# A change to a kernel

A Trainium2 kernel in raw Bass. Each change is traced through the code before it is run; then its result is given, and at the end why.

## The inputs

From the reference program:

~~~python
D_MODEL = 1024
BATCH = 1
SEQ = 512
DEPTH = 2
GRID_W = 64
CTX_LEN = 256
D_MIX = D_MODEL
BRANCH_W = D_MIX // 2
A_HEADS = 8
A_QK = BRANCH_W // (2 * A_HEADS)
A_V = 2 * A_QK
CONV_W = 3
C_HEADS = 8
C_HEAD_DIM = BRANCH_W // C_HEADS
NA_KH = 8
NA_KW = 16
D_GROUPS = 8
D_GROUP_W = BRANCH_W // D_GROUPS
Q_BLOCK = 128
ROPE_BASE = 10000.0
EPS = 1e-6
N_EVEN = (DEPTH + 1) // 2
N_ODD = DEPTH // 2
EVEN_IN = 8 * BRANCH_W
ODD_IN = 6 * BRANCH_W
N_MIXERS = 2
N_ATTN_LAYERS = (DEPTH + 1) // 2
N_SGU_LAYERS = DEPTH // 2
N_HEADS = 16
N_KV_HEADS = 4
HEAD_DIM = 64
Q_PER_KV = N_HEADS // N_KV_HEADS
WINDOW = 128
BLOCK = 128
Q_DIM = N_HEADS * HEAD_DIM
KV_DIM = N_KV_HEADS * HEAD_DIM
QKV_DIM = Q_DIM + 2 * KV_DIM
ALIBI_MAX_BIAS = 8.0
CHUNK = 128
SGU_HALF = 3 * D_MODEL
N_SGU_GROUPS = 8
SGU_GROUP_DIM = SGU_HALF // N_SGU_GROUPS
D_FF = 2816
CONV_WIDTH = 3
_drawn_inputs = setup_inputs
def setup_inputs(seed=0):
    out = dict(first_inputs(seed))
    for name, value in second_inputs(seed + 1).items():
        if name != "x":
            out[name + "_2"] = value
    return out
def setup_inputs(seed=0):
    import zlib
    import numpy as np
    out = dict(_drawn_inputs(seed))
    spreads = {}
    factors = {'lam_a': 8.0,
     'rpb_c': 6.061,
     'sgu_ln_g_2': 4.099,
     'sgu_ln_b_2': 8.0,
     'sgu_b_s_2': 2.931,
     'ffn_conv_b_2': 3.935}
    for name, (base, spread) in spreads.items():
        noise = np.random.default_rng([zlib.crc32(name.encode()), seed]).standard_normal(out[name].shape)
        drawn = base * np.exp(spread * noise) if base else spread * noise
        out[name] = __import__('jax').numpy.asarray(drawn.astype(out[name].dtype))
    for name, factor in factors.items():
        out[name] = (out[name] * factor).astype(out[name].dtype)
    return out
~~~

## The kernel

This version passes the check below. Parts that the changes do not touch are left out, as marked.

~~~python
import math
from contextlib import ExitStack
import numpy as np
import concourse.bass as bass
from concourse import mybir
from concourse.alu_op_type import AluOpType as ALU
ACT = mybir.ActivationFunctionType
AX = mybir.AxisListType.X
F32 = mybir.dt.float32
F32R = mybir.dt.float32r
ds = bass.ds
P = 128
D = 1024
KT = D // P
TX, TC = 512, 256
TA = TX + TC
WORK = 32768
RING = 3
# ... lines 19 to 52 left out
def build_kernel(nc, dram, out):
    with ExitStack() as ctx:
        def sem(name):
            return ctx.enter_context(nc.semaphore(name))
# ... lines 57 to 61 left out
        whi = sb("whi", [P, RING, 2048])
        ring_at = (nc.sbuf_base + 31) // 32 * 32
        raw = sb("raw", [P, RING, 2048])
        wlo = nc.alloc_sbuf_tensor_at("wlo", [P, RING, 2048], F32, offset=ring_at)
# ... lines 66 to 92 left out
        ps = ctx.enter_context(nc.psum_tensor("ps", [P, 8, 512], F32))
# ... lines 94 to 123 left out
        o1hi, o1lo = parts("o1hi", 0, [KT, TX]), parts("o1lo", 4096, [KT, TX])
# ... lines 125 to 146 left out
        acc = temp[:, 2 * TA:3 * TA]
# ... lines 148 to 153 left out
        raw_loaded = [sem(f"raw_loaded{i}") for i in range(RING)]
        split_done = sem("split_done")
        panel_done = sem("panel_done")
        params_in, consts_in, x_in, out_done = sem("params_in"), sem("consts_in"), sem("x_in"), sem("out_done")
        dve_order, act_order = sem("dve_order"), sem("act_order")
        mod_rows, mod_cols = sem("mod_rows"), sem("mod_cols")
        wide_done = sem("wide_tile_done")
        cond_ready = sem("cond_ready")
        mod_ready = sem("mod_ready")
# ... lines 163 to 171 stand in the diff
        n_rt = sem("norm_root")
        n_tile = sem("norm_tile_summed")
        c_sq, c_acc, c_mm, c_rt = (sem(n) for n in ("ctx_squares", "ctx_added", "ctx_summed", "ctx_root"))
        c_full = sem("ctx_pre1_full")
# ... lines 176 to 182 stand in the diff
                                                              "gate_b_made", "b_made"))
        rot_mm, rot_done = sem("rotated"), sem("rope_done")
        mod_in, mod1_in, mod_used, late_in = ([sem(f"mod_in{i}") for i in range(6)], sem("mod1_in"),
                                                sem("mod_used"), sem("late_in"))
        ea = {k: sem(f"even_{k}") for k in ("scores", "negmax", "exp", "probs", "transposed",
                                            "bank_shared", "copied", "pv", "out", "hi", "lo", "sq", "sums", "var", "root",
                                            "inverse", "spread", "normed", "mixed", "lam", "lam_exp")}
        oa = {k: sem(f"odd_{k}") for k in ("scores", "negmax", "exp", "transposed", "bank_shared",
                                           "copied", "copied_dve", "pv", "out", "hi", "lo", "bias_in", "bias",
                                           "inverse", "spread", "normed", "mixed_hi", "mixed_d", "mixed")}
        o_free = sem("odd_free")
        fo = {k: sem(f"fourier_{k}") for k in ("const", "folded", "half", "copied", "full", "out")}
        y_free = {k: sem(f"{k}_free") for k in ("out0", "out1", "wo", "ffn0_out", "sgu_out", "ffn1_out")}
        v_free, kdup = sem("v_copied"), sem("k_doubled")
        alibi_ready, dist_in = sem("alibi_ready"), sem("dist_in")
        swa_even = sem("swa_even_heads")
        sa = {k: sem(f"swa_{k}") for k in ("scores", "negmax", "exp", "probs", "transposed",
                                           "copied", "pv", "out", "hi", "lo", "mixed")}
        ff = {k: sem(f"ffn_{k}") for k in ("scaled", "tap", "taps", "gelu", "gated")}
        q_scaled, u_scaled = sem("qk_scaled"), sem("sgu_u_scaled")
        sg = {k: sem(f"sgu_{k}") for k in ("v", "moments", "root", "normed", "gelu", "gated",
# ... lines 204 to 216 left out
        def _(sp):
# ... lines 218 to 221 left out
            def load(phase, k, n):
                if n >= RING:
                    sp.wait_ge(panel_done, n - RING + 1)
                sp.dma_start(raw[:, n % RING, 0:WIDTH_OF[n]], dram[phase][k, :, :])\
                    .then_inc(raw_loaded[n % RING], 16)
# ... lines 227 to 236 stand in the diff
            sp.dma_start(small[:], dram["dft64"]).then_inc(consts_in, 16)
            sp.dma_start(mask64[:], dram["mask64"]).then_inc(consts_in, 16)
            for e in range(2, 16):
                load("even", e, e)
# ... lines 241 to 248 left out
            for phase, count, width in PHASES[1:]:
# ... lines 250 to 268 left out
        def _(pe):
# ... lines 270 to 277 left out
            def x_part(n, bank, j, kt, hi, lo, first, last):
                return mm3(ps[:, bank, :], w(n, 0, kt, at=j * P), w(n, 1, kt, at=j * P),
                           hi[:, kt, 0:TX], lo[:, kt, 0:TX], first, last)
# ... lines 281 to 283 left out
            def feature_panel(n, banks, cbank, hi, lo, kts=range(KT), between=None):
                pe.wait_ge(split_done, n + 1)
                for j in range(2):
                    if j and between is not None:
                        between()
                    for i, kt in enumerate(kts):
                        last = x_part(n, banks[j], j, kt, hi, lo, i == 0, i == KT - 1)
                        if cbank is not None:
                            last = ctx_part(n, cbank, j, kt, hi, lo, i == 0, i == KT - 1)
                last.then_inc(panel_done, 1)
            def paced_panel(n, banks, cbank, hi, lo, parts_made, kts=range(KT)):
                pe.wait_ge(split_done, n + 1)
# ... lines 296 to 304 left out
                last.then_inc(panel_done, 1)
            def paced_pair(n, hi, lo, parts_made):
                pe.wait_ge(split_done, n + 2)
                for kt in range(KT):
                    pe.wait_ge(parts_made, kt + 1)
                    for i in range(2):
                        for j in range(2):
                            last = x_part(n + i, 2 * i + j, j, kt, hi, lo, kt == 0, kt == KT - 1)
                        if kt == KT - 1:
                            last.then_inc(panel_done, 1)
# ... lines 315 to 321 left out
            def token_panel(n, bank, tiles, hi, lo):
                pe.wait_ge(split_done, n + 1)
# ... lines 324 to 326 left out
                last.then_inc(panel_done, 1)
# ... lines 328 to 338 left out
            def wide_second_half(n, banks, hi, lo):
                pe.wait_ge(split_done, n + 1)
# ... lines 341 to 344 left out
                last.then_inc(panel_done, 1)
            def mod_panel(layer, k):
                if layer == 0:
                    pe.wait_ge(mod_in[k // 2], 16)
                    panel = mod_w[k // 6][:, k % 6, :]
                else:
                    pe.wait_ge(mod1_in, 16 * (k + 1))
                    panel = mraw[:, :]
                if k + 12 * layer:
                    pe.wait_ge(mod_rows, 12 * layer + k)
                for half in range(2):
                    for g in range(4):
                        kt = 4 * half + g
                        last = pe.matmul(mod_bank(layer, k)[32 * g:32 * g + 32, :], cs[:, kt, :],
                                         panel[:, kt * 256:(kt + 1) * 256], start=half == 0, stop=half == 1)
                last.then_inc(mod_used, 1)
# ... lines 361 to 367 left out
            def column_sums(tile, tiles, first, last):
                for t in tiles:
# ... lines 370 to 375 stand in the diff
                    last = column_sums(sq[kt % 2], tiles, kt == 0, kt == KT - 1)
# ... lines 377 to 387 stand in the diff
                    o = rx[:, t * P:(t + 1) * P] if t < 4 else rc[:, (t - 4) * P:(t - 3) * P]
                    last = pe.matmul(o, root[:, t:t + 1].broadcast_to([P, P]), ident, start=True, stop=True)
                last.then_inc(n_mm, 1)
            def ctx_sums(i):
                pe.wait_ge(c_acc, ADDS * (i + 1))
                column_sums(acc, range(4, 6), True, False)
                pe.wait_ge(c_sq, KT * (i + 1))
                column_sums(sq[1], range(4, 6), False, True).then_inc(c_mm, 1)
# ... lines 396 to 400 left out
                last.then_inc(c_mm, 1)
            def transposed(o, in_):
# ... lines 403 to 416 stand in the diff
                if e in (6, 7, 8, 9):
                    pe.wait_ge(e_free, e - 1)
                elif e >= 10:
                    pe.wait_ge((zed, b_free)[s], (e - 8) // 2)
                elif e in (2, 3):
                    pe.wait_ge(e_free, e - 1)
                if e == 4:
                    pe.wait_ge(split_done, e + 1)
# ... lines 425 to 428 left out
                    last.then_inc(panel_done, 1)
# ... lines 430 to 487 left out
            def even_pv(p, half):
                hp, t, _ = EVEN_UNITS[2 * p]
                kts = (range(3 * half, 3 * half + 3), range(4 + half, 5 + half))[t >= 4]
# ... lines 491 to 536 left out
            def head_spread(t):
# ... lines 538 to 543 left out
                last.then_inc(ea["spread"], 1)
            p0 = FIRST["out0"]
            kts0 = (4, 5, 6, 7, 0, 1, 2, 3)
            def out0_pair(i):
                kt = kts0[i]
                if i == 0:
                    pe.wait_ge(split_done, p0 + 2)
                    pe.wait_ge(ea["exp"], 96)
                pe.wait_ge(ea["mixed"], i + 1)
                for k in range(2):
# ... lines 554 to 557 left out
                    if i == KT - 1:
                        last.then_inc(panel_done, 1)
# ... lines 560 to 569 left out
            def out_projection(phase, norm, hi, lo, parts_made, kts=range(KT)):
                p0 = FIRST[phase]
                for k in range(4):
                    s = k % 2
                    if k >= 2:
                        pe.wait_ge(y_free[phase], k - 1)
# ... lines 576 to 583 stand in the diff
            feature_panel(p0 + 2, (0, 1), 4, h1hi, h1lo, kts0)
            pe.wait_ge(y_free["out0"], 2)
            pe.wait_ge(n_sq, KT * NORM["post0"] + 4)
            pe.wait_ge(c_sq, 4)
            pe.wait_ge(split_done, p0 + 4)
            for j in range(2):
                for i, kt in enumerate(kts0):
                    last = x_part(p0 + 3, 2 + j, j, kt, h1hi, h1lo, i == 0, i == KT - 1)
# ... lines 592 to 598 stand in the diff
            spread("post0", range(4))
            ctx_sums(0)
            sums_by_tile("pre1", range(4))
            spread("pre1", range(4))
            p0 = FIRST["odd"]
            paced_pair(p0, h1hi, h1lo, n_ok["pre1"])
            ctx_spread(0)
            feature_panel(p0 + 2, (4, 5), None, h1hi, h1lo)
            pe.wait_ge(o_free, 1)
            feature_panel(p0 + 3, (0, 1), None, h1hi, h1lo)
            ctx_sums(1)
            pe.wait_ge(o_free, 2)
            feature_panel(p0 + 4, (2, 3), None, h1hi, h1lo, between=lambda: ctx_spread(1))
# ... lines 612 to 614 left out
            pe.wait_ge(c_ok["pre1"], KT)
# ... lines 616 to 618 left out
            pe.wait_ge(split_done, p0 + 9)
# ... lines 620 to 623 left out
            last.then_inc(panel_done, 1)
# ... lines 625 to 628 left out
            for t in range(2):
                for f in range(4):
# ... lines 631 to 635 left out
                    if f % 2:
                        last.then_inc(fo["half"], 1)
# ... lines 638 to 641 left out
            last.then_inc(fo["half"], 1)
# ... lines 643 to 708 left out
            def odd_spread(hp):
# ... lines 710 to 716 left out
                last.then_inc(oa["spread"], 1)
# ... lines 718 to 735 left out
            kts1 = (4, 5, 6, 7, 0, 1, 2, 3)
            pe.wait_ge(split_done, p0 + 2)
            pe.wait_ge(oa["exp"], 32)
            pe.wait_ge(oa["copied_dve"], 16)
            for i, kt in enumerate(kts1):
# ... lines 741 to 744 left out
                for k in range(2):
                    for j in range(2):
                        last = x_part(p0 + k, 3 + 2 * k + j, j, kt, o1hi, o1lo, i == 0, i == KT - 1)
                    if i == KT - 1:
                        last.then_inc(panel_done, 1)
            pe.wait_ge(oa["normed"], 4)
# ... lines 751 to 763 stand in the diff
                s = k % 3
                pe.wait_ge(q_scaled, k - 2)
                feature_panel(p0 + k, (2 * s, 2 * s + 1), None, h2hi, h2lo)
# ... lines 767 to 793 left out
            for u in range(16):
# ... lines 795 to 803 left out
                last.then_inc(sa["transposed"], 1)
                if u:
# ... lines 806 to 817 stand in the diff
                    b = 2 * (n % 3)
                    pe.wait_ge(ff["scaled"], layer * FT + n - 2)
                    feature_panel(p0 + n, (b, b + 1), None, h2hi, h2lo)
                pe.wait_ge(ff["scaled"], layer * FT + FT)
                long_out(f"ffn{layer}_out", f"ffnpost{layer}", FT // 2, ff["gated"], layer * FT)
            def long_out(phase, norm, kts, gated, made=0):
                p0 = FIRST[phase]
                for t in range(KT):
                    if t >= 4:
                        pe.wait_ge(y_free[phase], t - 3)
                        pe.wait_ge(n_sq, KT * NORM[norm] + t - 3)
                    for half in range(2):
                        n = p0 + 2 * t + half
# ... lines 831 to 842 stand in the diff
            for kt in range(KT):
                if kt % 4 == 0:
                    pe.wait_ge(split_done, p0 + kt // 4 + 1)
                pe.wait_ge(n_ok["mixpre1"], kt + 1)
                for t in range(4):
# ... lines 848 to 854 stand in the diff
            spread("mixpre1", range(4))
            wide_tile(p0 + 2, 0, 6, 2, h2hi, h2lo)
            pe.wait_ge(rx_copied, 3)
            wide_tile(p0 + 2, 0, 7, 3, h2hi, h2lo).then_inc(panel_done, 1)
            wide_second_half(p0 + 3, range(4, 8), h2hi, h2lo)
            for g in range(2, 6):
                base = 4 * (g % 2)
                pe.wait_ge(split_done, p0 + 2 * g + 1)
# ... lines 863 to 865 left out
                last.then_inc(panel_done, 1)
# ... lines 867 to 894 left out
        def _(act):
# ... lines 896 to 900 left out
            def tell(ins, done, value):
                ins.then_inc(done, 1)
                act.wait_ge(done, value)
            def copy(o, in_, func=ACT.Identity, **kw):
                return act.activation(o, in_, func, **kw)
            def square(key, kt, src, **kw):
                if key in BY_TILE:
# ... lines 908 to 914 stand in the diff
            def ctx_square(i, kt, src):
                if kt >= 2:
                    act.wait_ge(c_acc, ADDS * i + max(1, kt - 2))
                elif i:
                    act.wait_ge(c_mm, 1)
                copy(sq[kt % 2][:, TX:TA], src, ACT.Square).then_inc(c_sq, 1)
            def norm_root(key, tiles=range(4)):
                act.wait_ge(n_mm, 2 * NORM[key] + 1)
                tell(copy(root[:, tiles[0]:tiles[-1] + 1], sums[:, tiles[0]:tiles[-1] + 1], ACT.Sqrt, bias=eps[:, 0:1],
                          scale=1.0 / D), n_rt, 2 * NORM[key] + 1)
# ... lines 925 to 927 left out
            def hi_parts(key, hi, layer, ctx_too):
                for kt in range(KT):
                    full = sq[kt % 2]
                    act.wait_ge(n_full[key], (2 if ctx_too else 1) * (kt + 1))
# ... lines 932 to 937 stand in the diff
                    copy(h2hi[:, kt, :], x[:, kt, :], scale=gain(kt)).then_inc(n_hi[key], 1)
                    square(key, kt, x[:, kt, :])
                norm_root(key)
            def root_copy(key, count):
                act.wait_ge(n_mm, 2 * NORM[key] + 2)
# ... lines 943 to 953 left out
                 ACT.Silu).then_inc(cond_ready, 1)
            act.wait_ge(x_in, 32)
# ... lines 956 to 967 stand in the diff
                step(copy(co, ps[:, 4 + s, :].rearrange("p (j n) -> p j n", j=2), func, scale=scale))
                return copy(o, ps[:, 2 * s:2 * s + 2, :], func, scale=scale)
            for e in range(8):
# ... lines 971 to 973 left out
                if e == 5:
                    for t in range(6):
                        if t < 5:
                            act.wait_ge(wide_done, t + 1)
                        else:
                            act.wait_ge(panel_done, e + 1)
# ... lines 980 to 995 left out
            def even_hi(hp):
                slot, at = ESTK[hp // 2], hp % 2 * TA
                copy(whi[:, slot, at:at + TA].bitcast(F32R), eq[:, hp, :]).then_inc(ea["hi"], 1)
                copy(wlo[:, slot, at:at + TA].bitcast(F32R), ek[:, hp, :]).then_inc(ea["hi"], 1)
            for j in range(4):
                e = 8 + 2 * j
                act.wait_ge(panel_done, e + 1)
# ... lines 1003 to 1008 left out
                act.wait_ge(panel_done, e + 2)
# ... lines 1010 to 1031 left out
            def even_copy(u, late):
                kts = (range(4), range(4, 6))[late]
# ... lines 1034 to 1047 left out
            for u, (hp, t, a) in enumerate(EVEN_UNITS):
# ... lines 1049 to 1061 left out
                elif (t, a) == (5, 0):
# ... lines 1063 to 1067 left out
            act.wait_ge(ea["var"], 1)
            tell(copy(stat[:, 32:80], stat[:, 32:80], ACT.Sqrt, scale=1.0 / 64), ea["root"], 1)
            def out_copy(phase, norm, dst, bias=None, banks=(0, 2, 0, 2)):
# ... lines 1071 to 1078 stand in the diff
                        step(copy(dst[:, 2 * k, 0:TX], ps[:, b, :], bias=par(bias, 2 * k)))
                        last = copy(dst[:, 2 * k + 1, 0:TX], ps[:, b + 1, :], bias=par(bias, 2 * k + 1))
                    else:
                        last = copy(dst[:, 2 * k:2 * k + 2, 0:TX], ps[:, b:b + 2, :])
                    last.then_inc(y_free[phase], 1)
                norm_root(norm)
            for k in range(4):
                n, s = FIRST["out0"] + k, k % 2
                if k < 3:
                    act.wait_ge(panel_done, n + 1)
# ... lines 1089 to 1092 left out
                if k == 3:
                    copy(y1[:, 6:8, 0:TX], ps[:, 2:4, :]).then_inc(y_free["out0"], 1)
                    norm_root("post0")
                    act.wait_ge(panel_done, n + 1)
# ... lines 1097 to 1102 left out
            for kt in range(KT):
                act.wait_ge(n_ok["post0"], kt + 1)
# ... lines 1105 to 1107 left out
            def odd_out(k):
                b, s = k // 2, k % 2
                if b < 4 or b == 5:
                    act.wait_ge(panel_done, FIRST["odd"] + k + 1)
                if b == 4:
                    for t in range(3 * s, 3 * s + 3):
                        if t < 5:
                            act.wait_ge(wide_done, 6 + t)
                        else:
                            act.wait_ge(panel_done, FIRST["odd"] + 10)
# ... lines 1118 to 1130 left out
            for kt in range(KT):
                act.wait_ge(c_ok["post0"], kt + 1)
# ... lines 1133 to 1146 left out
            def odd_hi(hp):
                slot, at = OSTK[hp // 2], hp % 2 * TA
                act.wait_ge(panel_done, FIRST["odd"] + 11 + hp // 2)
                copy(whi[:, slot, at:at + TX].bitcast(F32R), oq[:, hp, :]).then_inc(oa["hi"], 1)
                copy(wlo[:, slot, at:at + TA].bitcast(F32R), ok[:, hp, :]).then_inc(oa["hi"], 1)
            act.wait_ge(c_ok["pre1"], KT)
# ... lines 1153 to 1156 left out
            for b in range(4):
                act.wait_ge(fo["half"], b + 1)
# ... lines 1159 to 1162 left out
            act.wait_ge(fo["half"], 5)
            tell(copy(fourx[0:1, :], ps[0:1, 2, :]), fo["copied"], 5)
            p0 = FIRST["odd"]
            act.wait_ge(panel_done, p0 + 12)
# ... lines 1167 to 1190 left out
            for p in range(16):
# ... lines 1192 to 1201 left out
                if 4 <= p < 8:
                    f = p - 4
                    copy(o1hi[:, 4 + f, :], ogd[:, f, :]).then_inc(oa["mixed_hi"], 1)
            for hp in range(4):
                act.wait_ge(oa["normed"], hp + 1)
                copy(o1hi[:, hp, :], oot[:, hp, :]).then_inc(oa["mixed_hi"], 1)
# ... lines 1208 to 1252 left out
            def swa_hi(g):
# ... lines 1254 to 1260 left out
                copy(wlo[:, SSTK[s], 0:TX].bitcast(F32R), skd[:, g, :]).then_inc(sa["hi"], 1)
            act.wait_ge(panel_done, FIRST["qkv"] + 6)
# ... lines 1263 to 1295 left out
            def long_copy(phase, norm):
                p0 = FIRST[phase]
                act.preload_act_table(ACT.Sqrt)
                for t in range(KT):
                    act.wait_ge(panel_done, p0 + 2 * t + 2)
                    square(norm, t, ps[:, t % 4, :])
                    copy(y2[:, t, :], ps[:, t % 4, :]).then_inc(y_free[phase], 1)
# ... lines 1303 to 1307 left out
            act.wait_ge(n_rt, 2 * NORM["mixpre1"] + 2)
            for g in range(6):
                for t in range(4):
                    if g and t < 3:
                        act.wait_ge(wide_done, 10 + 3 * (g - 1) + t + 1)
                    else:
                        act.wait_ge(panel_done, FIRST["sgu_v"] + 2 * g + 2)
# ... lines 1315 to 1329 left out
        def _(dve):
# ... lines 1331 to 1335 left out
            def tell(ins, done, value):
                ins.then_inc(done, 1)
                dve.wait_ge(done, value)
            def split_at(n):
                if n < N_PANELS:
                    slot, width = n % RING, WIDTH_OF[n]
                    dve.wait_ge(raw_loaded[slot], 16 * (n // RING + 1))
# ... lines 1343 to 1353 stand in the diff
                tell(dve.tensor_tensor(acc[:, TX:TA], a[:, TX:TA], b[:, TX:TA], ALU.add), c_acc, ADDS * i + kt)
            def split_tensor(hi, lo, at, full, done=None, value=None):
                step(dve.tensor_copy(hi[at], full))
                ins = dve.tensor_tensor(lo[at], full, hi[at].bitcast(F32), ALU.subtract)
                tell(ins, done, value) if done is not None else step(ins)
            def norm_inverse(key, tiles=4):
                dve.wait_ge(n_rt, 2 * NORM[key] + 1)
                tell(dve.reciprocal(root[:, 0:tiles], root[:, 0:tiles]), n_rt, 2 * NORM[key] + 2)
# ... lines 1362 to 1364 left out
            def pre_norm(key, ctx_too, hi, lo, mul, shift):
                dve.wait_ge(n_mm, 2 * NORM[key] + 2)
# ... lines 1367 to 1376 left out
                for kt in range(KT):
# ... lines 1378 to 1380 left out
                    if ctx_too:
                        dve.scalar_tensor_tensor(out=full[:, TX:TA], in0=cx[:, kt, :], scalar=mul(kt, 1), in1=rc,
                                                 op0=ALU.mult, op1=ALU.mult).then_inc(n_full[key], 1)
                    dve.scalar_tensor_tensor(out=full[:, 0:TX], in0=x[:, kt, :], scalar=mul(kt, 0), in1=rx,
                                             op0=ALU.mult, op1=ALU.mult).then_inc(n_full[key], 1)
# ... lines 1386 to 1389 left out
            def ctx_pre_norm(hi, lo, mul, shift):
                dve.wait_ge(c_mm, 4)
                def low(kt):
                    dve.wait_ge(c_hi, kt + 1)
                    dve.scalar_tensor_tensor(out=lo[:, kt, TX:TA], in0=sq[kt % 2][:, TX:TA], scalar=shift(kt),
                                             in1=hi[:, kt, TX:TA].bitcast(F32), op0=ALU.add, op1=ALU.subtract)\
                        .then_inc(c_ok["pre1"], 1)
                for kt in range(KT):
                    if kt >= 2:
                        dve.wait_ge(c_ok["pre1"], kt - 1)
# ... lines 1400 to 1404 left out
                dve.wait_ge(c_ok["pre1"], KT)
# ... lines 1406 to 1409 left out
            def post_norm(key, y, copied, mul):
                norm_inverse(key)
                dve.wait_ge(y_free[copied], KT if y is y2 else 4)
                dve.wait_ge(n_mm, 2 * NORM[key] + 2)
                for kt in range(KT):
                    normed(key, y, kt, mul)
            def post_then_scaled(post, y, copied, mul, pre, gain):
                def low(kt):
                    dve.wait_ge(n_hi[pre], kt + 1)
                    dve.scalar_tensor_tensor(out=h2lo[:, kt, :], in0=x[:, kt, :], scalar=gain(kt),
                                             in1=h2hi[:, kt, :].bitcast(F32), op0=ALU.mult, op1=ALU.subtract)\
                        .then_inc(n_ok[pre], 1)
                norm_inverse(post)
                dve.wait_ge(y_free[copied], KT if y is y2 else 4)
                dve.wait_ge(n_mm, 2 * NORM[post] + 2)
                for kt in range(KT):
                    normed(post, y, kt, mul)
                    if kt:
                        low(kt - 1)
# ... lines 1429 to 1443 stand in the diff
                    tell(dve.tensor_tensor(modc[layer][:, a:b, c], cols[:, a:b, c],
                                           par("b_mod", 24 * layer + a, b - a), ALU.add), mod_ready, count + c)
            def input_scale(layer):
                for c in range(2):
                    step(dve.scalar_tensor_tensor(out=amul[:, :, c], in0=modc[layer][:, 8:16, c], scalar=1.0,
                                                  in1=par("pre", 8 * layer, 8), op0=ALU.add, op1=ALU.mult))
# ... lines 1450 to 1452 left out
            dve.wait_ge(mod_cols, 8)
            modulation(0, 0, 16, 1)
# ... lines 1455 to 1460 stand in the diff
            modulation(0, 16, 24, 3)
            output_scale(0)
            dve.wait_ge(consts_in, 48)
            def rope(n):
                side, j = ROPE[n]
                src, tmp = (eq, ek)[side][:, j, 0:TX], acc[:, 0:TX]
# ... lines 1467 to 1469 left out
                tell(dve.tensor_tensor(src, src, tmp, ALU.add), rot_done, n + 1)
            def even_lo(hp):
                slot, at = ESTK[hp // 2], hp % 2 * TA
                for i, (lo, full, hi) in enumerate(((eql, eq, whi), (ekl, ek, wlo))):
# ... lines 1474 to 1526 left out
            for u, (hp, t, a) in enumerate(EVEN_UNITS):
# ... lines 1528 to 1534 left out
                dve.scalar_tensor_tensor(out=p[:, 0, 0:n], in0=p[:, 1, 0:n], scalar=stat[:, 16 + i:17 + i],
                                         in1=p[:, 0, 0:n], op0=ALU.mult, op1=ALU.add).then_inc(ea["probs"], 1)
# ... lines 1537 to 1561 left out
            for t in range(4):
                dve.wait_ge(ea["spread"], t + 1)
# ... lines 1564 to 1576 left out
            dve.wait_ge(n_mm, 2 * NORM["post0"] + 2)
# ... lines 1578 to 1592 left out
                tell(dve.tensor_tensor(cx[:, kt, :], cx[:, kt, :], y1c[:, kt, :], ALU.add), c_ok["post0"], kt + 1)
# ... lines 1594 to 1606 left out
            dve.tensor_tensor(fold[:, :, 1:256], oud[:, :, 1:256], mirrored, ALU.add).then_inc(fo["folded"], 1)
            dve.tensor_tensor(fold[:, :, 257:512], oud[:, :, 1:256], mirrored, ALU.subtract).then_inc(fo["folded"], 1)
# ... lines 1609 to 1654 left out
            def odd_normed(hp):
                dve.wait_ge(oa["spread"], hp + 1)
# ... lines 1657 to 1663 left out
            for p in range(16):
# ... lines 1665 to 1671 left out
                if p in (6, 11):
                    split_at(FIRST["out1"] + (p == 11))
# ... lines 1674 to 1678 left out
            odd_low(2)
            odd_normed(3)
# ... lines 1681 to 1691 stand in the diff
            split_at(p0 + 2)
            norm_inverse("mixpre0")
            split_at(p0 + 3)
            dve.wait_ge(rx_copied, 1)
            for k in range(5):
                s = k % 3
                dst = sq8[:, 2 * k:2 * k + 2, :] if k < 4 else sk2[:]
                dve.wait_ge(panel_done, p0 + k + 1)
                tell(dve.tensor_tensor(dst, ps[:, 2 * s:2 * s + 2, :], rxs[:].unsqueeze(1).broadcast_to([P, 2, TX]),
                                       ALU.mult), q_scaled, k + 1)
                if k in (1, 2):
                    split_at(p0 + k + 3)
            dve.wait_ge(panel_done, p0 + 6)
# ... lines 1705 to 1746 left out
            def ffn(layer, post, y, copied, mul):
                p0 = FIRST[f"ffn{layer}_in"]
                c0 = layer * FT
                pre = f"ffnpre{layer}"
# ... lines 1751 to 1760 left out
                for n in range(FT):
                    s, b = n % 2, 2 * (n % 3)
                    dve.wait_ge(panel_done, p0 + n + 1)
# ... lines 1764 to 1768 left out
                    step(dve.scalar_tensor_tensor(out=tap[s][:, 1:512], in0=gu[s][:, 0, 0:511],
                                                  scalar=par("cw1", c0 + n), in1=tap[s][:, 1:512],
                                                  op0=ALU.mult, op1=ALU.add))
                    tell(dve.scalar_tensor_tensor(out=tap[s][:, 2:512], in0=gu[s][:, 0, 0:510],
                                                  scalar=par("cw0", c0 + n), in1=tap[s][:, 2:512],
                                                  op0=ALU.mult, op1=ALU.add), ff["taps"], c0 + n + 1)
                    if 0 < n < FT - 1:
                        split_at(p0 + n + 3)
                gate(FT - 1)
                long_splits(f"ffn{layer}_out", f"ffnpost{layer}")
# ... lines 1779 to 1787 stand in the diff
            p0 = FIRST["sgu_v"]
            split_at(p0 + 2)
            norm_inverse("mixpre1")
# ... lines 1791 to 1794 left out
            for n in range(11):
                split_at(p0 + n + 3)
# ... lines 1797 to 1828 left out
            for k in range(12):
                split_at(p0 + k + 2)
                dve.wait_ge(panel_done, p0 + k + 1)
# ... lines 1832 to 1842 left out
        def _(pool):
# ... lines 1844 to 1846 left out
            def lo_part(done, count, hi, full, out):
                pool.tensor_tensor(out.bitcast(F32R), full, hi, ALU.subtract).then_inc(done, 1)
# ... lines 1849 to 1865 left out
            pool.wait_ge(n_ok["mixpre0"], KT)
# ... lines 1867 to 1991 left out
~~~

## The check

Each version is built for the chip and then run in the instruction-level simulator with its race detector on. The run must end, and the outputs must be finite and agree with the reference within bounds. A version can fail by a data race, a semaphore race, a deadlock, NaN or inf, wrong values, a read of memory that it has not written, or a refusal by the build. The simulator fills memory that was never written with NaN and refuses most reads of bytes that still belong to an earlier tile. The race detector takes semaphore waits and drains, with what follows from them, as order. Queue order serves between TensorE's matmuls and transposes, except in the row-tile case below; on another engine it does not order a compute instruction's write after an earlier compute instruction's read, whatever the distance. It also counts as data races, when nothing orders them, two engines on one PSUM bank and 32-partition quadrant, reads included; two matmuls from different row tiles of one tiling mode into one bank and quadrant; and two Pool instructions in which different Q7 cores both read or both write the same 16 partitions, the cores being counted from each operand's start partition. A wait on an engine's compute instruction covers its earlier compute instructions. Most reads of SBUF or PSUM bytes last written under another tensor's name are refused, padding included.

## Change 1, to the kernel above

~~~diff
--- before.py
+++ after.py
@@ -163,9 +163,10 @@
         NORMS = ["pre0", "post0", "pre1", "post1", "mixpre0", "mixpost0", "ffnpre0", "ffnpost0",
                  "mixpre1", "mixpost1", "ffnpre1", "ffnpost1"]
         NORM = {k: i for i, k in enumerate(NORMS)}
-        BY_TILE = {"pre0": 0, "pre1": 1}
-        ADDED = {k: i for i, k in enumerate(k for k in NORMS if k not in BY_TILE)}
+        BY_TILE = {"pre1": 0}
         ADDS = KT - 2
+        ADDED = {k: 0 if k == "pre1" else KT - 1 if "pre" in k else ADDS for k in NORMS}
+        ADD_AT = {k: sum(ADDED[j] for j in NORMS[:i]) for i, k in enumerate(NORMS)}
         n_sq = sem("norm_squares")
         n_acc = sem("norm_added")
         n_mm = sem("norm_summed")
@@ -176,7 +177,9 @@
         c_hi, c_ok = sem("ctx_pre1_hi"), {k: sem(f"ctx_{k}_done") for k in ("post0", "pre1")}
         rx_copied = sem("root_copied")
         out0_x = sem("out0_last_x")
-        n_full = {k: sem(f"{k}_full") for k in BY_TILE}
+        out_half = sem("out_last_half")
+        cast_ahead = sem("second_panel_cast")
+        n_full = {k: sem(f"{k}_full") for k in ("pre0", "pre1")}
         n_hi = {k: sem(f"{k}_hi") for k in NORMS if "pre" in k}
         n_ok = {k: sem(f"{k}_done") for k in NORMS}
         e_free, zed, cb_in, sg_in, b_free = (sem(n) for n in ("e_free", "z_made", "cb_copied",
@@ -227,10 +230,12 @@
             def load_mod0(i):
                 sp.dma_start(mod_w[i // 3][:, 2 * (i % 3):2 * (i % 3) + 2, :],
                              dram["mod0"][2 * i:2 * i + 2, :, :].rearrange("k p n -> p k n")).then_inc(mod_in[i], 16)
-            for i in range(4):
-                load_mod0(i)
-            for k in range(2):
-                load("even", k, k)
+            load_mod0(0)
+            load_mod0(1)
+            load("even", 0, 0)
+            load_mod0(2)
+            load_mod0(3)
+            load("even", 1, 1)
             for i in range(4, 6):
                 load_mod0(i)
             sp.dma_start(wave[:], dram["wave"]).then_inc(consts_in, 16)
@@ -370,6 +375,16 @@
                     done = pe.matmul(ps[:, 6, 48 + t:49 + t], tile[:, t * P:(t + 1) * P], ones[:, 0:1],
                                      start=first and t == tiles[0], stop=last, skip_group_check=True)
                 return done
+            def last_out_panel(n, banks, hi, lo, norm, kts=range(KT)):
+                pe.wait_ge(split_done, n + 1)
+                for j in range(2):
+                    for i, kt in enumerate(kts):
+                        if (j, i) == (1, 4):
+                            acc_sums(norm)
+                        last = x_part(n, banks[j], j, kt, hi, lo, i == 0, i == KT - 1)
+                    if j == 0:
+                        last.then_inc(out_half, 1)
+                last.then_inc(panel_done, 1)
             def sums_by_tile(key, tiles):
                 for kt in range(KT):
                     pe.wait_ge(n_sq, KT * NORM[key] + kt + 1)
@@ -377,11 +392,15 @@
                     if kt < KT - 1:
                         last.then_inc(n_tile, 1)
                 last.then_inc(n_mm, 1)
-            def sums_added(key):
-                pe.wait_ge(n_acc, ADDS * ADDED[key] + ADDS)
+            def acc_sums(key):
+                pe.wait_ge(n_acc, ADD_AT[key] + ADDS)
                 column_sums(acc, range(4), True, False)
+            def last_sums(key):
                 pe.wait_ge(n_sq, KT * NORM[key] + KT)
                 column_sums(sq[1], range(4), False, True).then_inc(n_mm, 1)
+            def pre_sums(key, tiles=range(4)):
+                pe.wait_ge(n_acc, ADD_AT[key] + KT - 1)
+                column_sums(acc, tiles, True, True).then_inc(n_mm, 1)
             def spread(key, tiles):
                 pe.wait_ge(n_rt, 2 * NORM[key] + 2)
                 for t in tiles:
@@ -403,14 +422,16 @@
                 return pe.transpose(o, in_, ident)
             pe.wait_ge(params_in, 32)
             pe.wait_ge(cond_ready, 2)
-            sums_by_tile("pre0", range(6))
-            mod_panel(0, 0)
-            spread("pre0", range(6))
             for k in range(8):
-                if k:
-                    mod_panel(0, k)
+                mod_panel(0, k)
+                if k == 2:
+                    pe.wait_ge(n_rt, 1)
                 if k:
                     mod_columns(0, k - 1)
+                if k == 1:
+                    pre_sums("pre0", range(6))
+                elif k == 4:
+                    spread("pre0", range(6))
             mod_columns(0, 7)
             def even_panel(e):
                 s = e % 2
@@ -576,8 +597,10 @@
                         pe.wait_ge(n_sq, KT * NORM[norm] + 2 * (k - 1))
                     if k == 0:
                         paced_panel(p0, (0, 1), None, hi, lo, parts_made, kts)
+                    elif k < 3:
+                        feature_panel(p0 + k, (2 * s, 2 * s + 1), None, hi, lo, kts)
                     else:
-                        feature_panel(p0 + k, (2 * s, 2 * s + 1), None, hi, lo, kts)
+                        last_out_panel(p0 + k, (2 * s, 2 * s + 1), hi, lo, norm, kts)
             pe.wait_ge(y_free["out0"], 1)
             pe.wait_ge(n_sq, KT * NORM["post0"] + 2)
             pe.wait_ge(c_sq, 2)
@@ -592,7 +615,8 @@
             last.then_inc(out0_x, 1)
             for i, kt in enumerate(kts0):
                 ctx_part(p0 + 3, 5, 0, kt, h1hi, h1lo, i == 0, i == KT - 1)
-            sums_added("post0")
+            acc_sums("post0")
+            last_sums("post0")
             for i, kt in enumerate(kts0):
                 last = ctx_part(p0 + 3, 5, 1, kt, h1hi, h1lo, i == 0, i == KT - 1)
             last.then_inc(panel_done, 1)
@@ -751,13 +775,13 @@
             feature_panel(p0 + 2, (0, 1), None, o1hi, o1lo, kts1)
             pe.wait_ge(y_free["out1"], 1)
             pe.wait_ge(n_sq, KT * NORM["post1"] + 2)
-            feature_panel(p0 + 3, (3, 4), None, o1hi, o1lo, kts1)
+            last_out_panel(p0 + 3, (3, 4), o1hi, o1lo, "post1", kts1)
             pe.wait_ge(y_free["out1"], 2)
-            sums_added("post1")
+            last_sums("post1")
             spread("post1", range(4))
             p0 = FIRST["qkv"]
             paced_pair(p0, h2hi, h2lo, n_ok["mixpre0"])
-            sums_added("mixpre0")
+            pre_sums("mixpre0")
             feature_panel(p0 + 2, (4, 5), None, h2hi, h2lo)
             spread("mixpre0", range(4))
             for k in (3, 4):
@@ -806,12 +830,12 @@
                     swa_pv(u - 1)
             swa_pv(15)
             out_projection("wo", "mixpost0", h2hi, h2lo, sa["mixed"])
-            sums_added("mixpost0")
+            last_sums("mixpost0")
             spread("mixpost0", range(4))
             def ffn(layer):
                 p0 = FIRST[f"ffn{layer}_in"]
                 paced_pair(p0, h2hi, h2lo, n_ok[f"ffnpre{layer}"])
-                sums_added(f"ffnpre{layer}")
+                pre_sums(f"ffnpre{layer}")
                 feature_panel(p0 + 2, (4, 5), None, h2hi, h2lo)
                 spread(f"ffnpre{layer}", range(4))
                 for n in range(3, 22):
@@ -831,12 +855,14 @@
                         pe.wait_ge(split_done, n + 1)
                         if t == 0:
                             pe.wait_ge(gated, made + kts * (half + 1))
+                        if (t, half) == (KT - 1, 1):
+                            acc_sums(norm)
                         for kt in range(kts):
                             last = mm3(ps[:, t % 4, :], w(n, 0, kt, width=P), w(n, 1, kt, width=P),
                                        mhi[:, half * kts + kt, :], mlo[:, half * kts + kt, :],
                                        half == 0 and kt == 0, half == 1 and kt == kts - 1)
                         last.then_inc(panel_done, 1)
-                sums_added(norm)
+                last_sums(norm)
                 spread(norm, range(4))
             ffn(0)
             p0 = FIRST["sgu_v"]
@@ -848,7 +874,7 @@
                     last = wide_part(p0 + kt // 4, t, t, kt, h2hi, h2lo)
                 if kt % 4 == 3:
                     last.then_inc(panel_done, 1)
-            sums_added("mixpre1")
+            pre_sums("mixpre1")
             pe.wait_ge(split_done, p0 + 3)
             for t in range(2):
                 wide_tile(p0 + 2, 0, 4 + t, t, h2hi, h2lo)
@@ -908,7 +934,7 @@
                     if kt >= 2:
                         act.wait_ge(n_tile, (KT - 1) * BY_TILE[key] + kt - 1)
                 elif kt >= 2:
-                    act.wait_ge(n_acc, ADDS * ADDED[key] + max(1, kt - 2))
+                    act.wait_ge(n_acc, ADD_AT[key] + max(1, kt - 2))
                 if kt < 2 and NORM[key]:
                     act.wait_ge(n_mm, 2 * NORM[key] - 1)
                 copy(sq[kt % 2][:, 0:TX], src, ACT.Square, **kw).then_inc(n_sq, 1)
@@ -932,6 +958,9 @@
                     if ctx_too:
                         copy(hi[:, kt, TX:TA], full[:, TX:TA], bias=modc[layer][:, kt, 1:2]).then_inc(n_hi[key], 1)
                     copy(hi[:, kt, 0:TX], full[:, 0:TX], bias=modc[layer][:, kt, 0:1]).then_inc(n_hi[key], 1)
+                    if ctx_too and kt == 4:
+                        act.wait_ge(raw_loaded[1], 16)
+                        copy(whi[:, 1, :].bitcast(F32R), raw[:, 1, :]).then_inc(cast_ahead, 1)
             def scaled_parts(key, after, gain):
                 for kt in range(KT):
                     act.wait_ge(n_ok[after], kt + 1)
@@ -956,12 +985,13 @@
             act.preload_act_table(ACT.Sqrt)
             for kt in range(KT):
                 if kt >= 2:
-                    act.wait_ge(n_tile, kt - 1)
+                    act.wait_ge(n_acc, ADD_AT["pre0"] + max(1, kt - 2))
                 step(copy(sq[kt % 2][:, TX:TA], cx[:, kt, :], ACT.Square))
                 square("pre0", kt, x[:, kt, :])
-            norm_root("pre0", range(6))
             for k in range(8):
                 mod_row(0, k)
+                if k == 1:
+                    norm_root("pre0", range(6))
             hi_parts("pre0", h1hi, 0, True)
             def features_out(n, s, o, co, func=ACT.Identity, scale=1.0):
                 act.wait_ge(panel_done, n + 1)
@@ -1071,8 +1101,11 @@
                 act.preload_act_table(ACT.Sqrt)
                 for k in range(4):
                     n, b = FIRST[phase] + k, banks[k]
-                    act.wait_ge(panel_done, n + 1)
                     for j in range(2):
+                        if k == 3 and j == 0:
+                            act.wait_ge(out_half, 1 if phase == "out1" else 2)
+                        else:
+                            act.wait_ge(panel_done, n + 1)
                         kw = dict(bias=par(bias, 2 * k + j)) if bias else {}
                         square(norm, 2 * k + j, ps[:, b + j, :], **kw)
                     if bias:
@@ -1343,11 +1376,11 @@
                     step(dve.tensor_copy(whi[:, slot, 0:width].bitcast(F32R), raw[:, slot, 0:width]))
                     tell(dve.tensor_tensor(wlo[:, slot, 0:width].bitcast(F32R), raw[:, slot, 0:width],
                                            whi[:, slot, 0:width], ALU.subtract), split_done, n + 1)
-            def add_square(key, kt):
+            def add_square(key, kt, n_tok=TX):
                 n = KT * NORM[key]
                 dve.wait_ge(n_sq, n + kt + 1)
                 a, b = (sq[0], sq[1]) if kt == 1 else (acc, sq[kt % 2])
-                tell(dve.tensor_tensor(acc[:, 0:TX], a[:, 0:TX], b[:, 0:TX], ALU.add), n_acc, ADDS * ADDED[key] + kt)
+                tell(dve.tensor_tensor(acc[:, 0:n_tok], a[:, 0:n_tok], b[:, 0:n_tok], ALU.add), n_acc, ADD_AT[key] + kt)
             def add_ctx_square(i, kt):
                 dve.wait_ge(c_sq, KT * i + kt + 1)
                 a, b = (sq[0], sq[1]) if kt == 1 else (acc, sq[kt % 2])
@@ -1429,15 +1462,17 @@
                     if kt >= 2:
                         add_square(pre, kt - 1)
                 low(KT - 1)
+                add_square(pre, KT - 1)
             step(dve.memset(eps[:], EPS))
             dve.wait_ge(params_in, 32)
             dve.memset(cs[:], 0.0).then_inc(cond_ready, 1)
             step(dve.tensor_scalar(subl[:], par("subln", 0), 1.0 - LAM0, None, ALU.mult))
             step(dve.tensor_scalar(bq8[:], par("b_qkv", 0, 8), 0.125, None, ALU.mult))
             dve.wait_ge(cond_ready, 1)
+            for kt in range(1, KT):
+                add_square("pre0", kt, TA)
             norm_inverse("pre0", 6)
-            for n in range(2):
-                split_at(n)
+            split_at(0)
             def modulation(layer, a, b, count):
                 cols = ps[:, 6, 64 * layer:64 * layer + 48].rearrange("p (k c) -> p k c", c=2)
                 for c in range(2):
@@ -1455,6 +1490,8 @@
             input_scale(0)
             pre_norm("pre0", True, h1hi, h1lo, lambda kt, c: amul[:, kt, c:c + 1],
                      lambda kt, c: modc[0][:, kt, c:c + 1])
+            dve.wait_ge(cast_ahead, 1)
+            tell(dve.tensor_tensor(wlo[:, 1, :].bitcast(F32R), raw[:, 1, :], whi[:, 1, :], ALU.subtract), split_done, 2)
             for n in range(2, 4):
                 split_at(n)
             dve.wait_ge(mod_cols, 12)
@@ -1681,11 +1718,13 @@
             odd_low(3)
             def out_splits(phase, key):
                 p0 = FIRST[phase]
-                for k in range(4):
+                for k in range(3):
                     split_at(p0 + k + 2)
-                    for kt in ((), (1,), (2, 3), (4, 5))[k]:
+                    for kt in ((), (1,), (2, 3))[k]:
                         add_square(key, kt)
-                add_square(key, 6)
+                for kt in (4, 5, 6):
+                    add_square(key, kt)
+                split_at(p0 + 5)
             out_splits("out1", "post1")
             post_then_scaled("post1", y1, "out1", lambda kt: gmul[:, kt, 0:1], "mixpre0", lambda kt: par("mix_pre", kt))
             p0 = FIRST["qkv"]
@@ -1779,9 +1818,9 @@
             def long_splits(phase, norm):
                 p0 = FIRST[phase]
                 for i in range(16):
-                    split_at(p0 + i + 2)
                     if i >= 4 and i % 2 == 0:
                         add_square(norm, i // 2 - 1)
+                    split_at(p0 + i + 2)
             ffn(0, "mixpost0", ywo, "wo", lambda kt: par("mix_post", kt))
             post_then_scaled("ffnpost0", y2, "ffn0_out", lambda kt: par("ffn_post", kt), "mixpre1",
                              lambda kt: par("mix_pre", 8 + kt))
~~~

### Trace

1. Inventory in diff order.
   - Tables: `BY_TILE` keeps only pre1; `ADDED`/`ADD_AT` renumber `n_acc`.
   - Semaphores: `out_half`, `cast_ahead` are new; `n_full` keeps its two keys.
   - SP: even panels 0 and 1 load earlier among the `load_mod0` calls.
   - PE: `last_out_panel`, `acc_sums`, `last_sums`, `pre_sums` (bank 6, columns 48 up) are new. The pre0 sums and spread move inside the mod loop. `out_projection`, post0, post1, the scaled norms and `long_out` use the new helpers.
   - ACT: the `square` wait and pre0 loop wait change, `norm_root("pre0")` moves after `mod_row(0,1)`, `hi_parts` casts raw slot 1 into `whi` slot 1, and `out_copy` waits on `out_half`.
   - DVE: `add_square` gets a width, a seventh add follows `low(KT-1)`, pre0 adds are TA wide, panel 1's low half comes after `pre_norm`, and `out_splits`/`long_splits` are reordered.

2. `n_acc` numbering. The counts are pre0 7, post0 6, pre1 0, post1 6, mixpre0 7, mixpost0 6, ffnpre0 7, ffnpost0 6, and so on. `ADD_AT` is 0, 7, 13, 13, 19, 26, 32, 39, 45, 52, 58, 65. Does the DVE issue exactly that many? The new loop issues pre0 1..7. `out_splits` issues 1; 2,3; 4,5,6. `long_splits` issues 1..6 at i=4,6,...,14. `post_then_scaled` issues 1..6 in its loop plus the new 7. Each `tell` value matches its total. The post0 adds are left out, but post1 starting at 13 needs six, as before.

3. pre0 squares. kt=0 and 1 write `sq[0]` and `sq[1]` with no wait. kt=2 waits `n_acc` ≥ 1, when add 1 has read both. kt=4 waits 2, when add 2 has read `sq[0]`. kt=7 waits 5, when add 5 has read `sq[1]`. The context square precedes the x square on ACT, so `n_sq` covers it and the TA-wide add sees both parts. The DVE reaches its adds after `params_in` and `cond_ready` 1, which its own memset raises, so ACT's wait closes no cycle.

4. Startup order, looked at for a deadlock. PE k=0 runs `mod_panel(0,0)`. At k=1 it waits `mod_rows` 1, runs the panel and columns 0, then `pre_sums` waits `n_acc` 7, for which ACT squares and DVE adds suffice. ACT runs rows 0 and 1, then `norm_root` waits `n_mm` 1. At k=2 PE issues `mod_panel(0,2)`, which needs `mod_rows` 2, and only then waits `n_rt` 1; ACT needs that panel only for row 2. At k=4 `spread` waits `n_rt` 2, from `norm_inverse("pre0", 6)`, which comes straight after the adds. No cycle.

5. Bank 6 in that stretch. Does ACT's read of `sums` meet a PE write? `mod_columns(0,1)` writes bank 6 behind `pe.wait_ge(n_rt, 1)`. `mod_panel(0,2)` goes to `mod_bank`, whose definition is left out. Formerly `mod_panel(0,0)` was issued after the sums with no wait on ACT while ACT read them, so that panel's bank was not 6; panel 2 has the same parity and likely the same bank. Likewise `spread` formerly overlapped ACT's row 0 read and now overlaps row 4. `pre_sums` with start clears bits over the bank, not data (the Trainium skill, PSUM), so columns 0 keep their values. Tiles 1..5 find clear bits and overwrite.

6. `acc` during pre0. Who else holds these bytes? `acc` is a view of `temp`; what else occupies that part at startup is left out. The printed next writer is `rope` on the DVE, after `norm_inverse` waited `n_rt` 1, hence after `n_mm` 1 and PE's read. First write precedes first read: add 1 reads only `sq`. `pre_norm` overwriting `sq` follows the DVE's own waited adds.

7. Panel 1 cast. ACT waits `raw_loaded[1]` 16 and copies 2048 columns. An even panel is two j blocks of 128 by 8 kt, which is 2048, so no unwritten column is read. `wlo` lies over `raw` at `ring_at`: could its write precede ACT's read? `dve.wait_ge(cast_ahead, 1)` stands before the subtract. That wait also gives the DVE the DMA order through ACT. Slot 1's next load, panel 4, needs `panel_done` 2, so 16 is the only value then. The count goes 1 from `split_at(0)`, 2 here, then 3. Nothing in `pre_norm` waits on PE's panel 1, so the late split only delays. Whether other `hi_parts` calls set `ctx_too` is not printed; the key pre1 has separate context helpers, so one call is consistent.

8. `last_out_panel`, out1. The j=0 group fills bank 3 and raises `out_half` to 1. ACT squares bank 3 while PE writes banks 4 and 6: different banks. Square 6 waits `n_acc` 17, after add 4 read `sq[0]`. At (1,4) PE waits 19, which is add 6, needing square 6, which of this panel needs only `out_half`. Does a split hold the DVE up? Before adds 4..6 comes `split_at(p0+4)`, whose load needs panel p0+1 done. `split_at(p0+5)` needs p0+2 and comes afterwards. Panel p0+3 needs `split_done` p0+4, given at k=1. No loop.

9. Partial sum in bank 6. Between `acc_sums` and `last_sums` only `x_part` into bank 4 runs, so no start clears bank 6's bits and the last squares accumulate. Older readers of bank 6 are behind the DVE's adds and ACT's squares, both awaited through `n_acc`. Square 7 writes `sq[1]` after add 5 and after `panel_done`, hence after PE's read of `acc`.

10. wo. k=3 uses banks 2 and 3, and `out_half` reaches 2, matching `1 if phase == "out1" else 2`. out0 has its own inline copies and does not use it. Bank 2 is freed by `y_free` 2 from k=1.

11. Long outputs. Adds now precede splits. At i=4 add 1 needs panels to p0+3; splits reach p0+5. At i=12 add 5 needs panels to p0+11; splits reach p0+13. At i=14 add 6 needs panels to p0+13; splits reach p0+15, and PE's final panel needs just that. Its `acc_sums` waits add 6. Banks 3 and 6 do not meet. No deadlock.

12. Scaled norms. Add 7 waits square 7, which waits `n_acc` +5. `pre_sums` waits +7 after the paced panels. The next norm's squares 0 and 1 wait `n_mm` ≥ 2N−1, covering PE's read of `acc` and, through `n_acc`, both reads of `sq`. pre1 keeps `n_tile` with base 0, which is right now that pre0 no longer increments it.

13. Weighing. No printed line leaves an access open. The riskiest new access is the DVE subtract into `wlo` slot 1 over the bytes ACT reads as `raw`; `dve.wait_ge(cast_ahead, 1)` closes it. What remains is the unseen layout of `temp` at startup and `mod_bank`. The forecast is a pass.

Verdict before the run: it passes the check (chance of passing: 84 in 100).

### Result

The version passed the check.

## Why change 1 passed

A near version failed with a data race:

~~~text
PsumBankConflict: PSUM bank conflict (core 0): Activation READ(ps) and the earlier PE WRITE(ps) both use PSUM bank 6, partitions 0-31, and nothing orders them: the earlier instruction is PE instruction #34 and engine Activation is only synchronized with PE instructions through #24.
Prior Instruction I-558 :  PE Matmult out=[dt.float32@ps_set+3078:[[4096, 128], [1, 2]]] in=[dt.float32@pc_set+815:[[817, 128], [1, 2]], dt.float32@rows_76_set+384:[[512, 128], [1, 128]]] start_tensor_calc=True stop_tensor_calc=True tile_size=(128, 128) tile_position=(0, 0)  update:S[mod_cols]++1
[cut]
~~~

From that version to this one:

~~~diff
--- before.py
+++ after.py
@@ -425,4 +425,6 @@
             for k in range(8):
                 mod_panel(0, k)
+                if k == 2:
+                    pe.wait_ge(n_rt, 1)
                 if k:
                     mod_columns(0, k - 1)
~~~

The easiest place to break was PSUM bank 6 in the startup loop. `pre_sums("pre0", range(6))` leaves the sums there at k=1. ACT's `norm_root("pre0", range(6))`, now after `mod_row(0, 1)`, reads them, while PE goes on to k=2, where `mod_columns(0, 1)` writes the same bank.

ACT's wait on `n_mm` orders its read only after the sums. The line for the other direction is `pe.wait_ge(n_rt, 1)`, placed before those columns. ACT raises `n_rt` when the root is done, so later PE column writes follow the read.

The near version lacks only that wait. Its message names a PE matmul at `ps_set+3078`, which is 6·512+6, so bank 6, columns 6 and 7. That is the second pair of `mod_columns(0, 1)`, and it matches the input offset 384 = 3·128 and the update of `mod_cols`. The ACT read is likely `norm_root`; the message does not name its instruction. ACT was synchronized with PE only through #24, not #34.

Disjoint columns do not help. The check's rule and the Trainium skill's PSUM page both forbid two engines on one bank and quadrant unordered. Before the change, `spread("pre0", range(6))` waited for `n_rt` 2 ahead of all column writes and protected them.

On a chip. No chip run of this version is shown, and a pass in the simulator leaves that open.

The trace in hindsight. The forecast was right. Step 5 decided it: it named the `mod_columns(0,1)` write to bank 6 and the wait that holds it behind ACT's read. Step 4 rightly found no cycle through that wait. One detail of step 1 is false: among the SP loads only even panel 0 moves earlier; panel 1 keeps its place, still after four `load_mod0` calls and panel 0. Nothing in the forecast rests on it. Step 5's claim about `mod_panel(0,2)` rested on an inferred parity of the unprinted `mod_bank`, and step 5 also took the banks of `spread` from the old overlap. Step 6 left open what else lives in `temp`, and step 7 whether another `hi_parts` call sets `ctx_too`. The pass settles these doubts for the simulator only. Step 13 ranked the `wlo` subtract as riskiest; the near run shows that the bank 6 wait was also essential.

To carry over. When a sum in PSUM is moved in among other matmuls to the same bank and quadrant, check that each later PE write there, at other columns too, is ordered behind the reader's completion or ahead of its read, and that the reader does not itself need work queued behind a wait on it.
